# A change to a kernel

A Trainium2 kernel in Tile. Each change is traced through the code before it is run; then its result is given, and at the end why.

## The inputs

From the reference program:

~~~python
D_MODEL = 1024
BATCH = 1
SEQ = 1024
DEPTH = 1
DEC_BATCH = 8
DEC_SEQ = 16
PAST_LEN = 1024
CHUNK = 64
HEAD_DIM = 64
N_HEADS = D_MODEL // HEAD_DIM
N_HEADS_SB = N_HEADS // 2
N_HEADS_CB = N_HEADS - N_HEADS_SB
W_SB = N_HEADS_SB * HEAD_DIM
W_CB = N_HEADS_CB * HEAD_DIM
MIX_WIDTH = W_SB + W_CB
BAND_CHUNKS = 8
BAND = BAND_CHUNKS * CHUNK
REL_MAX = 128
D_FF = -(-8 * D_MODEL // (3 * 256)) * 256
PLE_DIM = 256
QBLOCK = 128
EPS = 1e-6
kernel_name = "hymba_stickbreak_chunkband_stream_step"
_drawn_inputs = setup_inputs
def setup_inputs(seed: int = 0) -> dict:
    key = jax.random.key(seed)
    ks = jax.random.split(key, 24)
    n = jax.random.normal
    f = jnp.float32
    lb = min(BAND, PAST_LEN)
    return {
        "x_prompt": n(ks[0], (BATCH, SEQ, D_MODEL), f),
        "x_sample": n(ks[1], (DEC_BATCH, DEC_SEQ, D_MODEL), f),
        "p_prompt": n(ks[2], (DEPTH, BATCH, SEQ, PLE_DIM), f),
        "p_sample": n(ks[3], (DEPTH, DEC_BATCH, DEC_SEQ, PLE_DIM), f),
        "cache_sb_k": n(ks[4], (DEPTH, DEC_BATCH, PAST_LEN, N_HEADS_SB, HEAD_DIM), f),
        "cache_sb_v": n(ks[5], (DEPTH, DEC_BATCH, PAST_LEN, N_HEADS_SB, HEAD_DIM), f),
        "cache_cb_k": n(ks[6], (DEPTH, DEC_BATCH, lb, N_HEADS_CB, HEAD_DIM), f),
        "cache_cb_v": n(ks[7], (DEPTH, DEC_BATCH, lb, N_HEADS_CB, HEAD_DIM), f),
        "g_mix": 1.0 + 0.05 * n(ks[8], (DEPTH, D_MODEL), f),
        "w_in": n(ks[9], (DEPTH, D_MODEL, 3 * MIX_WIDTH), f) * D_MODEL ** -0.5,
        "rel_table": 0.5 * n(ks[10], (DEPTH, 2 * REL_MAX + 1, N_HEADS_CB), f),
        "g_out_sb": 1.0 + 0.05 * n(ks[11], (DEPTH, W_SB), f),
        "g_out_cb": 1.0 + 0.05 * n(ks[12], (DEPTH, W_CB), f),
        "w_out": n(ks[13], (DEPTH, MIX_WIDTH, D_MODEL), f) * MIX_WIDTH ** -0.5,
        "g_ffn": 1.0 + 0.05 * n(ks[14], (DEPTH, D_MODEL), f),
        "w_gate": n(ks[15], (DEPTH, D_MODEL, D_FF), f) * D_MODEL ** -0.5,
        "w_up": n(ks[16], (DEPTH, D_MODEL, D_FF), f) * D_MODEL ** -0.5,
        "w_down": n(ks[17], (DEPTH, D_FF, D_MODEL), f) * D_FF ** -0.5,
        "g_ple": 1.0 + 0.05 * n(ks[18], (DEPTH, D_MODEL), f),
        "w_ple_gate": n(ks[19], (DEPTH, D_MODEL, D_MODEL), f) * D_MODEL ** -0.5,
        "w_ple_proj": n(ks[20], (DEPTH, PLE_DIM, D_MODEL), f) * PLE_DIM ** -0.5,
        "g_final": 1.0 + 0.05 * n(ks[21], (D_MODEL,), f),
    }
def setup_inputs(seed=0):
    import zlib
    import numpy as np
    out = dict(_drawn_inputs(seed))
    spreads = {}
    factors = {'g_ple': 21.545}
    for name, (base, spread) in spreads.items():
        noise = np.random.default_rng([zlib.crc32(name.encode()), seed]).standard_normal(out[name].shape)
        drawn = base * np.exp(spread * noise) if base else spread * noise
        out[name] = __import__('jax').numpy.asarray(drawn.astype(out[name].dtype))
    for name, factor in factors.items():
        out[name] = (out[name] * factor).astype(out[name].dtype)
    return out
~~~

## The kernel

This version passes the check below. Parts that the changes do not touch are left out, as marked.

~~~python
from contextlib import ExitStack
from itertools import zip_longest
import numpy as np
import concourse.bacc as _bacc
import concourse.bass as bass
import concourse.tile as tile
from concourse import mybir
from concourse._compat import with_exitstack
from concourse.bass_utils import run_bass_kernel_spmd as _run
from concourse.masks import make_identity
F32 = mybir.dt.float32
F32R = mybir.dt.float32r
BF16 = mybir.dt.bfloat16
AF = mybir.ActivationFunctionType
ALU = mybir.AluOpType
AX = mybir.AxisListType
PSUM = bass.MemoryType.PSUM
DRAM = bass.MemoryType.DRAM
P = 128
D = 1024
KT = 8
NP = 8
NT = 9
HD = 64
DFF = 2816
EPS = 1e-6
NEG = -1e30
LATE = 2
SKEW = 2
R2 = 1.2
LAG, RAWS, PT = 5, 7, 2
VLAG, AHEAD = (2, 1), 2
# ... lines 33 to 70 left out
):
    nc = tc.nc
    V, A, G, T = nc.vector, nc.scalar, nc.gpsimd, nc.tensor
    cst = ctx.enter_context(tc.tile_pool(name="cst", bufs=1))
    dram = ctx.enter_context(tc.tile_pool(name="dram", bufs=1, space=DRAM))
    ident = cst.tile([P, P], F32, name="ident")
    make_identity(nc, ident)
    identb = cst.tile([P, P], BF16, name="identb")
    V.tensor_copy(identb, ident)
    maskb = cst.tile([P, P], BF16, name="maskb")
# ... lines 81 to 83 left out
    nhalf = cst.tile([P, 16], F32, name="nhalf")
    V.memset(nhalf, -0.5)
    g_out = cst.tile([P, KT], F32, name="g_out")
    zero = cst.tile([P, P], F32, name="zero")
# ... lines 88 to 91 left out
    ]
    y_tok = [y_prompt[0, t * P : (t + 1) * P, :] for t in range(NP)] + [y_sample.rearrange("b i d -> (b i) d")]
    def mm3(out, ah, al, bh, bl, start, stop):
        T.matmul(out, lhsT=ah, rhs=bh, start=start, stop=False)
        T.matmul(out, lhsT=ah, rhs=bl, start=False, stop=False)
        T.matmul(out, lhsT=al, rhs=bh, start=False, stop=stop)
    def sub(eng, out, a, hi):
        eng.tensor_tensor(out, a, hi.bitcast(F32), op=ALU.subtract)
    def rstd_of(pool, ss, n, scale, tag):
        r = pool.tile([P, n], F32, name="r_" + tag, tag="r_" + tag)
        V.tensor_scalar(r[:, :n], ss, scale, EPS, op0=ALU.mult, op1=ALU.add)
        G.tensor_tensor(r[:, :n], r[:, :n], nhalf[:, :n], op=ALU.pow)
        return r
    def load_row(pool, src, tag):
        t_ = pool.tile([P, D], F32, name="row_" + tag, tag=tag)
        nc.sync.dma_start(t_, src.broadcast_to([P, D]))
        return t_
    class Chunks:
        def __init__(self, pool, pre, width, raws, pairs, raw_width=None):
            self.pool, self.pre, self.width, self.raws, self.pairs = pool, pre, width, raws, pairs
            self.raw_width = raw_width or width
        def raw(self, src, k, n):
            r = self.pool.tile([P, self.raw_width], F32, name=self.pre + "raw", tag=self.pre + "raw", bufs=self.raws)
            v = r[:, : k * n].rearrange("p (k n) -> p k n", k=k)
            nc.sync.dma_start(v, src)
            return v
        def pair(self, k, n):
            out = []
            for part in ("hi", "lo"):
                t_ = self.pool.tile([P, self.width], F32R, name=self.pre + part, tag=self.pre + part, bufs=self.pairs)
                out.append(t_[:, : k * n].rearrange("p (k n) -> p k n", k=k))
            return out
        def parts(self, v, k, n, cuts, eng=None):
            h, l = self.pair(k, n)
            s = k // cuts
            for i in range(cuts):
                o = slice(i * s, (i + 1) * s)
                A.copy(h[:, o], v[:, o])
                sub(eng or G, l[:, o], v[:, o], h[:, o])
            return h, l
        def load(self, src, k, n, cuts=2):
            return self.parts(self.raw(src, k, n), k, n, cuts)
    def cols(w, c, n=256):
        return w[:, c * n : (c + 1) * n].rearrange("(k p) c -> p k c", p=P)
    class Transposed:
        def __init__(self):
            self.t = [[[None, None] for g in range(3)] for n in "hl"]
        def add(self, pool, half, name, gs=range(3)):
            for g in gs:
                for n in range(2):
                    self.t[n][g][half] = pool.tile([P, KT // 2, 384], F32R, name=f"{name}{'hl'[n]}{g}{half}")
        def rows(self, g, k):
            return [self.t[n][g][k // 4][:, k % 4] for n in range(2)]
        def tok(self, t, k):
            g, o = divmod(t, 3)
            return [v[:, o * P : (o + 1) * P] for v in self.rows(g, k)]
        def dst(self, t, half):
            g, o = divmod(t, 3)
            return [self.t[n][g][half][:, :, o * P : (o + 1) * P] for n in range(2)]
    class Halves:
        def __init__(self, pool):
            self.b = [[[pool.tile([P, 4, 512], F32R, name=f"hT{k}{n}{x}") for x in "hl"] for k in range(2)]
                      for n in range(2)]
            self.last = [pool.tile([P, KT, P], F32R, name="hT8" + x) for x in "hl"]
        def rows(self, n, k):
            return [v[:, k % 4] for v in self.b[n][k // 4]]
        def tok(self, t, k):
            if t == NP:
                return [v[:, k] for v in self.last]
            return [v[:, (t % 4) * P : (t % 4 + 1) * P] for v in self.rows(t // 4, k)]
        def dst(self, t, half):
            if t == NP:
                return [v[:, half * 4 : half * 4 + 4] for v in self.last]
            return [v[:, :, (t % 4) * P : (t % 4 + 1) * P] for v in self.b[t // 4][half]]
    def transposed(pst, h, hT, t):
        for half in range(2):
            dh, dl = hT.dst(t, half)
            pt = pst.tile([P, 512], F32, name="pt", tag="T")
            for j in range(4):
                c = (half * 4 + j) * P
                T.transpose(pt[:, j * P : (j + 1) * P], h[:, c : c + P], ident)
            pv = pt.rearrange("p (k n) -> p k n", k=4)
            A.copy(dh, pv)
            sub(V, dl, pv, dh)
    def normed(pool, x, g_row, t, bufs=2):
        h = pool.tile([P, D], F32, name="hrow", tag="hrow", bufs=bufs)
        ss = pool.tile([P, 1], F32, name="ss", tag="ss")
        A.activation(h, x, AF.Square, accum_out=ss)
        r = rstd_of(pool, ss, 1, 1.0 / D, "n")
        V.scalar_tensor_tensor(h, x, r[:, 0:1], g_row, op0=ALU.mult, op1=ALU.mult)
        return h
    qkT = [[[dram.tile([4, P, NT * P], F32, name=f"{nm}T{g}{n}") for n in "hl"] for nm in "qk"] for g in range(2)]
    vhl = [dram.tile([2, NT * P, 512], F32, name=f"v{g}") for g in range(2)]
    mixp = [dram.tile([P, NP, P], F32, name=f"mixp{i}") for i in range(7)]
    proj = dram.tile([NT * P, D], F32, name="proj")
    resid = dram.tile([NT * P, D], F32, name="resid")
    x1d = dram.tile([NT * P, D], F32, name="x1d")
    actd = [dram.tile([P, 2, NT * P], F32, name=f"act{i}") for i in range(DFF // 256)]
    actsd = [dram.tile([P, 3, 512], F32, name=f"acts{i}") for i in range(DFF // 256 - 1)]
    mixs = [dram.tile([P, 512], F32, name=f"mixs{i}") for i in range(2)]
    kv_prompt = {(0, 1): sb_k_p, (0, 2): sb_v_p, (1, 1): cb_k_p, (1, 2): cb_v_p}
    kv_sample = {(0, 1): sb_k_s, (0, 2): sb_v_s, (1, 1): cb_k_s, (1, 2): cb_v_s}
    def qkv(ch, hT, stg, keyp, first, second):
        def parts(n, src, scale=1.0):
            both = stg.tile([P, 2, 384], F32R, name="sq", tag="sq")
            hl = [both[:, x, :n] for x in range(2)]
            if scale == 1.0:
                A.copy(hl[0], src)
                sub(V, hl[1], src, hl[0])
            else:
                A.activation(hl[0], src, AF.Copy, scale=scale)
                V.scalar_tensor_tensor(hl[1], src, scale, hl[0].bitcast(F32), op0=ALU.mult, op1=ALU.subtract)
            return [x.bitcast(F32) for x in hl]
        def parts_out(grp, w, c, lo, n, src):
            hl = parts(n, src, (1.0, (1 - 2 * grp) * HD**-0.5)[w == 0])
            for x in range(2):
                nc.sync.dma_start(qkT[grp][w][x][c, :, lo : lo + n], hl[x])
        def rows_of(t, wts):
            ps_ = ps["o"].tile([P, 256], F32, name="ps", tag="O")
            for k in range(KT):
                mm3(ps_, *hT.tok(t, k), wts[0][:, k], wts[1][:, k], k == 0, k == KT - 1)
            return ps_
        def last_tile(grp, w, c, wts):
            st = stg.tile([P, 3, 256], F32, name="st", tag="st", bufs=2)[:, 0]
            A.copy(st, rows_of(NP, wts))
            if w:
                nc.sync.dma_start(kv_sample[grp, w][0, :, :, c * 4 : c * 4 + 4, :].rearrange("b i h d -> (b i) (h d)"), st)
            yield
            pt = ps["t"].tile([P, 256], F32, name="pt", tag="T")
            for pr in range(2):
                T.transpose(pt[:, pr * P : (pr + 1) * P], st[:, pr * P : (pr + 1) * P], ident)
            hl = parts(256, pt, (1.0, (1 - 2 * grp) * HD**-0.5)[w == 0])
            for x in range(2):
                nc.sync.dma_start(qkT[grp][w][x][c * 2 : c * 2 + 2, :, NP * P :].rearrange("c p n -> p c n"),
                                  hl[x].rearrange("p (c n) -> p c n", c=2))
        def columns(grp, w, c, wts):
            last = last_tile(grp, w, c, wts)
            if w == 0 and grp:
                last = iter(())
                yield from last_tile(grp, w, c, wts)
            for n in range(2):
                for pr in range(2):
                    m = slice(pr * P, (pr + 1) * P)
                    ps_ = ps["o"].tile([P, 512], F32, name="ps", tag="O")
                    for k in range(KT):
                        mm3(ps_, wts[0][:, k, m], wts[1][:, k, m], *hT.rows(n, k), k == 0, k == KT - 1)
                        if k == 3:
                            yield
                    kept_ = w and (n or not grp)
                    if kept_:
                        u = keyp["p"].tile([P, 512], F32, name="u", tag="u", bufs=3)
                        (V.tensor_copy if pr else A.copy)(u, ps_)
                    for o in (0, 256):
                        parts_out(grp, w, c * 2 + pr, n * 512 + o, 256, ps_[:, o : o + 256])
                    yield
                    if kept_:
                        pt = ps["t"].tile([P, 512], F32, name="pt", tag="T")
                        for t in range(4):
                            T.transpose(pt[:, t * P : (t + 1) * P], u[:, t * P : (t + 1) * P], ident)
                        st = keyp["p"].tile([P, 512], F32, name="kn", tag="kn", bufs=3)
                        (A.copy if pr else V.tensor_copy)(st, pt)
                        first_row = n * 512 - grp * 512
                        nc.sync.dma_start(
                            kv_prompt[grp, w][0, 0, first_row : first_row + 512, c * 4 + pr * 2 : c * 4 + pr * 2 + 2, :]
                            .rearrange("(t p) h d -> p t (h d)", p=P),
                            st.rearrange("p (t m) -> p t m", t=4))
            yield from last
        def others(grp, w, c, wts, gs):
            for g in gs:
                st = stg.tile([P, 3, 256], F32, name="st", tag="st", bufs=2)
                for o in range(3):
                    ps_ = rows_of(g * 3 + o, wts)
                    (V.tensor_copy if o % 2 else A.copy)(st[:, o], ps_)
                    yield
                if w == 1:
                    for pr in range(2):
                        pt = ps["t"].tile([P, 384], F32, name="pt", tag="T")
                        for o in range(3):
                            T.transpose(pt[:, o * P : (o + 1) * P], st[:, o, pr * P : (pr + 1) * P], ident)
                        parts_out(grp, 1, c * 2 + pr, g * 384, 384, pt)
                else:
                    for o in range(3):
                        sv = stg.tile([P, 2, 384], F32R, name="sv", tag="sq").rearrange("p a b -> p (a b)")[:, :512]
                        sv = sv.rearrange("p (h x d) -> p h x d", h=4, x=2)
                        flat = st[:, o].rearrange("p (h d) -> p h d", d=HD)
                        A.copy(sv[:, :, 0, :], flat)
                        sub(G, sv[:, :, 1, :], flat, sv[:, :, 0, :])
                        tok = slice((g * 3 + o) * P, (g * 3 + o + 1) * P)
                        nc.sync.dma_start(vhl[grp][c, tok, :], sv.bitcast(F32).rearrange("p h x d -> p (h x d)"))
                first = 4 if grp else 0
                ts_ = [t for t in range(g * 3, g * 3 + 3) if first <= t < NP]
                if ts_:
                    lo, hi = ts_[0], ts_[-1] + 1
                    nc.sync.dma_start(
                        kv_prompt[grp, w][0, 0, (lo - first) * P : (hi - first) * P, c * 4 : c * 4 + 4, :]
                        .rearrange("(t p) h d -> p t (h d)", p=P),
                        st[:, lo - g * 3 : hi - g * 3],
                    )
                if g == 2:
                    nc.sync.dma_start(
                        kv_sample[grp, w][0, :, :, c * 4 : c * 4 + 4, :].rearrange("b i h d -> (b i) (h d)"),
                        st[:, 2],
                    )
        loads = [(0, 1, 0), (0, 1, 1), (0, 0, 0), (0, 0, 1), (0, 2, 0), (0, 2, 1),
                 (1, 1, 0), (1, 1, 1), (1, 2, 0), (1, 2, 1), (1, 0, 0), (1, 0, 1)]
        ready = {}
        def load(i, cuts=2):
            if i < len(loads):
                grp, w, c = loads[i]
                ready[loads[i]] = ch.load(cols(w_in[0], (grp * 3 + w) * 2 + c), KT, 256, cuts)
        ready[loads[0]] = first
        for i, (grp, w, c) in enumerate(loads):
            if (grp, w, c) == (0, 2, 1):
                continue
            wts = ready[grp, w, c]
            if i == 0:
                for n, _ in enumerate(others(grp, w, c, wts, range(3))):
                    if n == 6:
                        ready[loads[1]] = ch.parts(second, KT, 256, 2)
# ... lines 311 to 322 left out
    def decode(grp, ch, dk):
# ... lines 324 to 328 left out
        def fetch(i):
            kind, n, c = seq[i]
            src = ((cache_sb_k, cache_cb_k) if kind == "k" else (cache_sb_v, cache_cb_v))[grp]
            src = src[0, n, c * 256 : (c + 1) * 256]
            raws[i] = ch.raw(src.rearrange("(n p) h d -> p n (h d)", p=P), 2, 512)
# ... lines 334 to 336 left out
        odd = dk.tile([P, 2], F32, name="odd")
        nc.sync.dma_start(odd, consts[:, 0:2])
        if grp == 0:
            causal = dk.tile([P, 16], F32, name="causal")
            nc.sync.dma_start(causal, consts[:, 2:18])
            causalb = dk.tile([P, 16], BF16, name="causalb")
            V.tensor_scalar(causalb, causal, -NEG, NEG, op0=ALU.mult, op1=ALU.add)
        else:
            bias = dk.tile([P, 528], F32, name="bias")
# ... lines 346 to 348 left out
        for what in "qk":
            for x in range(2):
                t_ = dk.tile([P, 4, P], F32, name=f"s{what}{x}", tag="slo" if x else f"s{what}", bufs=1)
                nc.sync.dma_start(t_, qkT[grp]["qk".index(what)][x][:, :, NP * P :].rearrange("c p n -> p c n"))
                parts.setdefault(what, []).append(t_)
            G.tensor_tensor(parts[what][0], parts[what][0], parts[what][1], op=ALU.add)
        new_q, new_k = parts["q"][0], parts["k"][0]
        sv = dk.tile([P, 2, 4, 2, HD], F32R, name="sv")
        nc.sync.dma_start(sv.bitcast(F32).rearrange("p c h x d -> p c (h x d)"),
                          vhl[grp][:, NP * P :, :].rearrange("c p n -> p c n"))
        new_v = dk.tile([P, 2, 4, HD], F32, name="nv")
# ... lines 360 to 362 left out
        qbd = [dk.tile([P, 4, 32], F32, name=f"qbd{i}") for i in range(2)]
# ... lines 364 to 366 left out
        def prepare(i):
# ... lines 368 to 375 left out
            if c == 0:
# ... lines 377 to 380 left out
                st["w"] = dk.tile([P, nkc * 256 + 16], F32, name="wdec", tag="w", bufs=3)
                if grp == 0:
                    st["keep"] = dk.tile([P, nkc * 256 + 16], F32, name="keep", tag="keep", bufs=2)
                st["mx"] = None
            kT = dk.tile([P, 4, 272], F32, name="kT", tag="kT", bufs=AHEAD + 1)
            for m in range(2):
                pt = ps["t"].tile([P, 512], F32, name="pt", tag="T")
# ... lines 388 to 393 left out
        def flip(srcs):
            pt = ps["d"].tile([P, 512], F32, name="pt", tag="T")
            for i, src in enumerate(srcs):
                T.transpose(pt[:, i * P : (i + 1) * P], src, ident)
            wt = dk.tile([P, 3, P], F32, name="wt", tag="wt", bufs=3)[:, : len(srcs)]
            A.copy(wt, pt[:, : len(srcs) * P].rearrange("p (n m) -> p n m", m=P))
            return wt
        def scores(st, c, kT, _):
# ... lines 402 to 405 left out
            sc = ps["s"].tile([P, 512], F32, name="sdec", tag="S")[:, :nk]
# ... lines 407 to 416 left out
            else:
                mx = dk.tile([P, 1], F32, name="mx", tag="mx", bufs=4)
# ... lines 419 to 421 left out
        def weights(st):
# ... lines 423 to 430 left out
            else:
                w, mx = st["w"], st["mx"]
                sm = dk.tile([P, 1], F32, name="sm", tag="sm", bufs=3)
                rs = dk.tile([P, 1], F32, name="rs", tag="rs", bufs=3)
# ... lines 435 to 437 left out
            wn = dk.tile([P, P], F32, name="wn", tag="wn", bufs=2)
# ... lines 439 to 442 left out
        def outputs(st, c, v, wt):
            blocks = [v[:, n] for n in range(2)]
            if c == 0:
                st["acc"] = ps["a"].tile([P, 2, HD], F32, name="acc", tag="A")
                blocks = [new_v] + blocks
            acc = st["acc"].rearrange("p a d -> p (a d)")
            for i, x in enumerate(blocks):
                for pr in range(4):
                    T.matmul(acc[pr * 32 : pr * 32 + 32], lhsT=wt[:, i, pr * 32 : pr * 32 + 32],
                             rhs=x[:, pr * P : (pr + 1) * P], start=(c == 0 and i == 0),
                             stop=(c == nkc - 1 and i == len(blocks) - 1))
        def finish(st):
            b, acc = st["b"], st["acc"]
            own = odd
            if st["rs"] is not None:
                own = dk.tile([P, 2], F32, name="own", tag="own", bufs=2)
                V.tensor_scalar(own, odd, st["rs"], None, op0=ALU.mult)
            ss = dk.tile([P, 1], F32, name="ssd", tag="ssd", bufs=2)
            on = dk.tile([P, 64], F32, name="on", tag="on", bufs=2)
            ow = dk.tile([P, 64], F32, name="ow", tag="ow", bufs=2)
# ... lines 463 to 469 left out
        for pieces in zip_longest(ks, vs):
            n = sum(x is not None for x in pieces)
            steps.append(range(at, at + n))
            at += n
        yield
# ... lines 475 to 491 left out
    def attention(ap_, ps, lag):
        def prepare(p8):
            grp, pr = divmod(p8, 4)
            st = {"pr": pr, "grp": grp}
            if grp:
                st["rs"] = ap_.tile([P, 2, NP], F32, name="rsum", tag="rsum", bufs=2)
            return st
        def head(st, hh):
            grp, pr = st["grp"], st["pr"]
            hs = slice(hh * 64, hh * 64 + 64)
            (qh, ql), (kh, kl) = [[qkT[grp][w][x][pr] for x in range(2)] for w in range(2)]
            qk = ap_.tile([P, 3 * D], F32R, name="qk", tag="qk", bufs=2)
            for j, parts in enumerate(((qh, ql), (kh, kh), (kl, kl))):
                for i in range(2):
                    nc.sync.dma_start(qk[i * 64 : i * 64 + 64, j * D : (j + 1) * D].bitcast(F32), parts[i][hs, :D])
            st[hh] = dict(zip(("qq", "kkh", "kkl"), (qk[:, j * D : (j + 1) * D] for j in range(3))))
            if st["grp"] and (pr or hh or "early" in ps):
                bias(st, hh)
        def values(st, hh):
            grp, pr = st["grp"], st["pr"]
            vk = ap_.tile([P, D], F32R, name="vk", tag="vk", bufs=2)
            hc = ((pr % 2) * 2 + hh) * P
            nc.sync.dma_start(
                vk.bitcast(F32).rearrange("p (t n) -> p t n", t=NP),
                vhl[grp][pr // 2, : NP * P, hc : hc + P].rearrange("(t p) n -> p t n", p=P),
            )
            st[hh]["v"] = vk.rearrange("p (t x d) -> p t x d", t=NP, x=2)
        def bias(st, hh):
            if st["pr"] or hh:
                toep = ap_.tile([P, (8 - hh * 2) * P], F32, name="toep", tag=f"keep{1 + hh}")[:, :640]
            else:
                toep = ps["early"].tile([P, 640], F32, name="toep", tag="toep", bufs=1)
# ... lines 524 to 531 left out
        def scores(st, hh, t):
# ... lines 533 to 537 left out
            w = ap_.tile([P, (t + 1) * P], F32, name="w", tag=f"wa{t}")[:, :n]
            if not grp:
                keep = ap_.tile([P, (7, 8, 6)[t % 3] * P], F32, name="keep", tag=f"keep{t % 3}")[:, :n]
# ... lines 541 to 543 left out
            for lo, hi in ((0, cut), (cut, n)):
                if lo == hi:
                    break
                sc = ps["s"].tile([P, 512], F32, name="S", tag="S")[:, : hi - lo]
                kc = slice(kb0 * P + lo, kb0 * P + hi)
                diag = not grp and hi == n
                T.matmul(sc, lhsT=hd["qq"][:, qs], rhs=hd["kkh"][:, kc], start=True, stop=False)
                T.matmul(sc, lhsT=hd["qq"][:, qs], rhs=hd["kkl"][:, kc], start=False, stop=not diag)
                if diag:
                    T.matmul(sc[:, hi - lo - P :], lhsT=identb, rhs=maskb, start=False, stop=True)
                if not grp:
                    A.activation(w[:, lo:hi], sc, AF.Sigmoid)
                    A.activation(keep[:, lo:hi], sc, AF.Sigmoid, scale=-1.0)
                else:
                    m = ap_.tile([P, 1], F32, name="mxp", tag="mxp", bufs=6)
                    V.tensor_tensor_reduce(w[:, lo:hi], sc, hd["toep"][:, 640 - n + lo : 640 - n + hi], 1.0,
                                           3e38 if mx is None else mx, ALU.add, ALU.min, accum_out=m)
                    mx = m
            if not grp:
                rev = keep[:, ::-1]
                V.tensor_tensor_scan(rev, rev, zero[:, 0:1].to_broadcast([P, n]), 1.0, op0=ALU.mult, op1=ALU.add)
                kept.append(G.tensor_tensor(w[:, : n - 1], w[:, : n - 1], keep[:, 1:], op=ALU.mult))
            else:
                A.activation(w, w, AF.Exp, bias=mx, scale=-1.0, accum_out=st["rs"][:, hh, t : t + 1])
            return w
        def flip(st, hh, t, w):
# ... lines 570 to 573 left out
            if t % 2 == 0:
                st["wt"] = [ap_.tile([P, 6 + g % 2 * 2, 256], F32R, name=f"wt{n}", tag=f"wta{n}{g % 2}") for n in "hl"]
            wth, wtl = st["wt"]
            nb = t + 1 - kb0
            for c0 in range(0, nb, 4):
                c1 = min(c0 + 4, nb)
                pt = ps["t"].tile([P, 512], F32, name="pt", tag="T")
# ... lines 581 to 588 left out
        def outputs(st, hh, g, wt):
# ... lines 590 to 593 left out
            po = ps["t"].tile([P, 512], F32, name="po", tag="T")
# ... lines 595 to 605 left out
            if g == 0:
                st["ob"] = ap_.tile([P, D], F32, name="ob", tag="ob", bufs=1)
            A.copy(st["ob"][:, g * 256 : g * 256 + 256], po[:, :256])
        def turn(st, hh):
            if hh == 0:
                st["osb"] = ap_.tile([P, NP, P], F32, name="osb", tag="osb", bufs=1)
                st["ss"] = ap_.tile([P, 2, NP], F32, name="sso", tag="sso", bufs=2)
            own = st["osb"][:, :, hh * HD : (hh + 1) * HD]
            for g in range(2):
                pt = ps["t"].tile([P, 512], F32, name="pt", tag="T")
# ... lines 616 to 640 left out
        def run(p8s):
            units = [(pr, hh, t) for pr in p8s for hh in range(2) for t in range(NP)]
            ws, wts = {}, {}
            for i in range(len(units) + lag + 4):
# ... lines 645 to 650 left out
                        elif pr < 7:
                            st[pr + 1] = prepare(pr + 1)
                            if pr != 3:
                                head(st[pr + 1], 0)
                    elif (pr, hh, t) == (3, 1, 6):
                        head(st[pr + 1], 0)
                    ws[i] = scores(st[pr], hh, t)
                j = i - lag
                if 0 <= j < len(units):
                    pr, hh, t = units[j]
                    wts[j] = flip(st[pr], hh, t, ws.pop(j))
                k = j - 2
                if 0 <= k < len(units):
                    pr, hh, t = units[k]
                    wt = wts.pop(k)
                    if t % 2:
                        outputs(st[pr], hh, t // 2, wt)
                m = k - 1
                if 0 <= m < len(units) and units[m][2] == NP - 1:
                    turn(st[units[m][0]], units[m][1])
                    if units[m][1]:
                        finish(st[units[m][0]])
                        done.append(units[m][0])
                yield
        st, done = {0: prepare(0)}, []
        head(st[0], 0)
        return run, st, done
    left, right = ExitStack(), ExitStack()
    ps = {}
    def pool(stack, name, side, bufs=1):
        return stack.enter_context(tc.tile_pool(name=name, bufs=bufs, side=side, reuse_waits="tile"))
    def banks(stack, side, **n):
        for k, m in n.items():
            ps[k] = stack.enter_context(
                tc.tile_pool(name=f"ps_{k}_{len(pool_names)}", bufs=m, space=PSUM, side=side, reuse_waits="tile")
            )
            pool_names.append(k)
    pool_names = []
    def advance(main, side, ratio, steps=None):
        due, n = 0.0, 0
        while steps is None or n < steps:
            if next(main, "end") == "end":
                break
            n += 1
            due += ratio
            while due >= 1.0:
                due -= 1.0
                next(side, None)
        return n
    ch = Chunks(pool(ctx, "w1", "left"), "w", 2048, 1, 2)
    hp = pool(right, "h1", "right")
    stg = pool(right, "stg", "right", 2)
    first, start = ExitStack(), ExitStack()
    banks(right, "right", o=2)
    banks(start, "left", t=4, g=1)
    hT = Halves(hp)
    all_engines = {getattr(mybir.EngineType, e) for e in ("PE", "Activation", "DVE", "Pool", "SP")}
    with tc.tile_pool(name="x1", bufs=2, side="right") as xp, tc.manual_schedule(engines=all_engines):
        xs = []
        for t in range(NT):
            xs.append(xp.tile([P, D], F32, name="x", tag="x", bufs=NT))
            nc.sync.dma_start(xs[t], x_tok[t])
            if t == 0:
                g1 = xp.tile([1, D], F32, name="g1", bufs=1)
                nc.sync.dma_start(g1, g_mix[0:1, :])
                w0 = ch.pool.tile([P, KT, 256], F32, name="wraw", tag="wraw", bufs=1)
                for i in range(4):
                    nc.sync.dma_start(w0[:, i * 2 : i * 2 + 2], cols(w_in[0], 2)[:, i * 2 : i * 2 + 2])
        ones = xp.tile([1, P], F32, name="ones", bufs=1)
        V.memset(ones, 1.0)
        g_row = ps["g"].tile([P, D], F32, name="g_row")
        for o in (0, 512):
            T.matmul(g_row[:, o : o + 512], lhsT=ones, rhs=g1[:, o : o + 512], start=True, stop=True)
        def row(t):
            return normed(xp, xs[t], g_row, t, 4)
        rows = [row(0)]
        w_first = ch.pair(KT, 256)
        for i in range(4):
            o = slice(i * 2, i * 2 + 2)
            A.copy(w_first[0][:, o], w0[:, o])
            sub(V if i == 3 else G, w_first[1][:, o], w0[:, o], w_first[0][:, o])
        transposed(ps["t"], rows.pop(0), hT, 0)
        rows += [row(1), row(2)]
        keyp, kstack = {}, ExitStack()
        project = qkv(ch, hT, stg, keyp, w_first, ch.raw(cols(w_in[0], 3), KT, 256))
        next(project)
        transposed(ps["t"], rows.pop(0), hT, 1)
        for t in range(2, NT):
            if t + 1 < NT:
                rows.append(row(t + 1))
            transposed(ps["t"], rows.pop(0), hT, t)
            next(project)
    start.close()
    keyp["p"] = pool(kstack, "keys", "right")
    banks(first, "left", t=2, s=1)
    advance(project, None, 0, 42 - (NT - 1))
    for i, g in enumerate((g_out_sb, g_out_cb)):
        nc.sync.dma_start(g_out[:, i * 4 : i * 4 + 4], g.rearrange("o (k p) -> p (o k)", p=P))
    dstack = ExitStack()
    banks(dstack, "right", d=2, a=1)
    dp = pool(first, "dA", "left")
    dec = decode(0, Chunks(dp, "d", 1024, RAWS, 2), dp)
    with tc.manual_schedule(engines={mybir.EngineType.PE}):
        advance(project, dec, R2, 30)
        for _ in dec:
            pass
    first.close()
    dstack.close()
    kstack.close()
    banks(left, "left", s=2, t=4)
    at = pool(left, "at", "left")
    run, pairs, done = attention(at, ps, LAG)
    att = run(range(8))
    advance(project, att, 1.625)
    right.close()
    banks(dstack, "right", d=1, a=1)
    dp = pool(dstack, "dB", "right")
    dec = decode(1, Chunks(dp, "d", 1024, RAWS - 1, 2), dp)
    pp = ps["early"] = pool(dstack, "pp", "right", 2)
    def embed():
        with tc.issue_after(kept[-1].ins):
            wj = ch.load(w_ple_proj[0].rearrange("(k p) c -> p k c", p=P), 2, D)
        def turned(t):
            pn = pp.tile([P, 256], F32, name="pn", tag="pn")
            nc.sync.dma_start(pn, p_tok[t])
            pt = ps["t"].tile([P, 512], F32, name="pt", tag="T")
            for j in range(2):
                T.transpose(pt[:, j * P : (j + 1) * P], pn[:, j * P : (j + 1) * P], ident)
            pT = [pp.tile([P, 2, P], F32R, name=f"pT{n}", tag=f"pT{n}", bufs=PT) for n in "hl"]
            pv = pt[:, :256].rearrange("p (k n) -> p k n", k=2)
            A.copy(pT[0], pv)
            sub(V, pT[1], pv, pT[0])
            return pT
        nxt = turned(0)
        yield
        for t in range(NT):
            pT = nxt
            for c in range(2):
                cs = slice(c * 512, c * 512 + 512)
                ps_ = ps["s"].tile([P, 512], F32, name="pj", tag="S")
                for k in range(2):
                    mm3(ps_, pT[0][:, k], pT[1][:, k], wj[0][:, k, cs], wj[1][:, k, cs], k == 0, k == 1)
                o = pp.tile([P, 512], F32, name="pjo", tag="pjo", bufs=2)
                A.copy(o, ps_)
                nc.sync.dma_start(proj[t * P : (t + 1) * P, cs], o)
                if c == 0 and t + 1 < NT:
                    nxt = turned(t + 1)
                yield
    def chain(*parts):
        for p_ in parts:
            yield from p_
    def along(a, b, ratio, due):
        for _ in a:
            yield
            due += ratio
            while due >= 1.0:
                due -= 1.0
                if next(b, "end") != "end":
                    yield
        yield from b
    next(dec)
    advance(att, dec, 0, 3)
    beside = along(dec, embed(), 1.2, -3.0)
    advance(att, beside, 1.0, 40)
    for _ in beside:
        pass
    dstack.close()
    hT = Transposed()
    hstack = [ExitStack(), ExitStack()]
    for half in (1, 0):
        hT.add(pool(hstack[half], f"h3{half}", "right"), half, "hU")
    mp = pool(dstack, "mp", "right", 2)
    banks(dstack, "right", m=2)
    def fetch_mix(k, g):
        n = min(3, NP - g * 3)
        m = mp.tile([P, 3, P], F32, name="mixn", tag="mixn", bufs=4)
        src = m[:, :n]
        if k < 7:
            nc.sync.dma_start(src, mixp[k][:, g * 3 : g * 3 + n])
        else:
            src = pairs[7]["osb"][:, g * 3 : g * 3 + n]
        if n < 3:
            nc.sync.dma_start(m[:, 2], mixs[k // 4][:, (k % 4) * P : (k % 4 + 1) * P])
        return [src[:, o] if o < n else m[:, 2] for o in range(3)]
    def turn_mix(k, g, srcs):
        pt = ps["m"].tile([P, 384], F32, name="pt", tag="M")
        for o, src in enumerate(srcs):
            T.transpose(pt[:, o * P : (o + 1) * P], src, ident)
        h, l = hT.rows(g, k)
        gk = g_out[:, k : k + 1]
        A.activation(h, pt, AF.Copy, scale=gk)
        V.scalar_tensor_tensor(l, pt, gk, h.bitcast(F32), op0=ALU.mult, op1=ALU.subtract)
    def mix(ks):
        got = []
        for k in ks:
            while k not in done:
                yield
            for g in range(3):
                got.append((k, g, fetch_mix(k, g)))
                if len(got) > 2:
                    turn_mix(*got.pop(0))
                yield
        for x in got:
            turn_mix(*x)
            yield
    def half_out():
        yield from mix(range(4))
        for c in range(2):
            wh, wl = out_weights(0, c)
            for t in range(NT):
                cs = slice(c * 512, (c + 1) * 512)
                xs = mp.tile([P, 512], F32, name="xs", tag="xs", bufs=3)
                nc.sync.dma_start(xs, x_tok[t][:, cs])
                acc = ps["m"].tile([P, 512], F32, name="acc", tag="M")
# ... lines 865 to 869 left out
    def out_weights(grp, c):
        return ch.load(w_out[0, grp * 512 : grp * 512 + 512, c * 512 : (c + 1) * 512].rearrange("(k p) c -> p k c", p=P),
                       4, 512)
    side = chain(half_out(), mix(range(4, 7)))
    advance(att, side, 1.0)
    for _ in side:
        pass
# ... lines 877 to 885 left out
    ps_o = ctx.enter_context(tc.tile_pool(name="p3o", bufs=4, space=PSUM, reuse_waits="tile"))
    ps_t = ctx.enter_context(tc.tile_pool(name="p3t", bufs=4, space=PSUM, reuse_waits="tile"))
    def bank(n=512):
        return ps_o.tile([P, 512], F32, name="ps", tag="O")[:, :n]
    def tbank(n=512):
        return ps_t.tile([P, 512], F32, name="pt", tag="T")[:, :n]
    def form(name):
        return [fp.tile([P, KT // 2, 512], F32R, name=name + n) for n in "hl"]
    h8 = [fp.tile([P, KT, P], F32R, name="h8" + n) for n in "hl"]
    T4, B22, B11, B21, T2, T3, T1 = [form(n) for n in ("T4", "B22", "B11", "B21", "T2", "T3", "T1")]
    g_row = load_row(xg, g_ffn[0:1, :], "grow")
    def gate_up(i):
        return ch.raw(cols((w_gate, w_up)[i % 2][0], i // 2), KT, 256)
    def gate_up_parts(v, eng=None):
        return ch.parts(v, KT, 256, 4, eng)
    raw = gate_up(0)
    def four(v):
        return v.rearrange("p (k n) -> p k n", k=4)
    def fetch(t, half):
        x = xg.tile([P, 512], F32, name="x" + "ab"[half], tag="x" + "ab"[half], bufs=(4, 2)[half])
        nc.sync.dma_start(x, resid[t * P : (t + 1) * P, half * 512 : half * 512 + 512])
        xs[t, half] = x
    def lower(t, half):
        acc = bank()
        for k in range(4):
            mm3(acc, *hT.tok(t, 4 + k), w_b[half][0][:, k], w_b[half][1][:, k], k == 0, k == 3)
        x = xs[t, half]
        V.tensor_tensor(x, x, acc, op=ALU.add)
        nc.sync.dma_start(x1d[t * P : (t + 1) * P, half * 512 : half * 512 + 512], x)
    def normed_halves(t, soon):
        x = [xs.pop((t, half)) for half in range(2)]
        h = xg.tile([P, D], F32, name="hrow", tag="hrow", bufs=1)
        ss = xg.tile([P, 2], F32, name="ss", tag="ss")
# ... lines 919 to 921 left out
        r = xg.tile([P, 1], F32, name="r_n", tag="r_n")
# ... lines 923 to 933 left out
    def spread(t, h):
# ... lines 935 to 939 left out
        if t < 4 or t == NP:
            dst = [[v[:, i * 4 : i * 4 + 4] for v in h8] for i in range(2)] if t == NP else [
                [v[:, :, s] for v in f] for f in (B11, B21)]
            for (hi, lo), p_ in zip(dst, pt):
                A.copy(hi, p_)
                sub(V, lo, p_, hi)
            first_half[t] = pt
            return
        (p0, p1), (q0, q1) = first_half.pop(t - 4), pt
        v, t1 = [four(xg.tile([P, 512], F32, name=nm, tag=nm, bufs=1)) for nm in ("t2", "t1")]
# ... lines 950 to 959 left out
    def product(out, a, b, more=False):
        for k in range(4):
            for n, (x, y) in enumerate(((0, 0), (0, 1), (1, 0))):
                T.matmul(out, lhsT=a[x][:, k], rhs=b[y][:, k], start=(not more and k == 0 and n == 0),
                         stop=(k == 3 and n == 2), skip_group_check=more)
    def quarter(w, k, f):
        return [v[:, k * 4 : k * 4 + 4, f * P : (f + 1) * P] for v in w]
    def decoded(w, e):
        for k in range(KT):
            mm3(e, h8[0][:, k], h8[1][:, k], w[0][:, k], w[1][:, k], k == 0, k == KT - 1)
        return e
    def first(w):
        a = bank()
        product(a, quarter(w, 0, 0), B11)
        u2 = p4.tile([P, 512], F32, name="u2", tag="u2")
        A.copy(u2, a)
        return a, u2
    def sums(v):
        (a11, a12), (a21, a22) = [[v[:, k * 4 : k * 4 + 4, f * P : (f + 1) * P] for k in range(2)] for f in range(2)]
        s1, s2, s3, s4 = [p4.tile([P, 4, P], F32, name=f"s{i}", tag=f"s{i}", bufs=1) for i in (1, 2, 3, 4)]
        V.tensor_tensor(s1, a21, a22, op=ALU.add)
        V.tensor_tensor(s2, s1, a11, op=ALU.subtract)
        V.tensor_tensor(s3, a11, a21, op=ALU.subtract)
        V.tensor_tensor(s4, a12, s2, op=ALU.subtract)
        return s1, s2, s3, s4
    def sum_parts(i, v, eng=G):
        out = [p4.tile([P, 4, P], F32R, name=f"S{i}{n}", tag=f"S{i}{n}", bufs=1) for n in "hl"]
        A.copy(out[0], v[i])
        sub(eng, out[1], v[i], out[0])
        return out
    A.activation(xg.tile([P, 1], F32, name="any", tag="r_n"), nhalf[:, 0:1], AF.Sigmoid)
# ... lines 991 to 993 left out
    with ExitStack() as planned:
        for i in range(NT + SKEW):
# ... lines 996 to 1013 left out
            if rows:
                spread(*rows.pop())
            rows.append((order[j], normed_halves(order[j], j >= NT - 2)))
        hstack[1].close()
        p4 = pool(hstack[0], "ph4", "right", 2)
        s = sums(raw)
        S = {1: sum_parts(1, s, V)}
# ... lines 1021 to 1024 left out
    with tc.tile_pool(name="ph4b", bufs=2, side="right", reuse_waits="tile") as p4b:
        def halved(out, src, other):
            if other is not None:
                V.tensor_tensor(out, other, src, op=ALU.mult)
                return
            t_ = p4b.tile([P, 512], F32, name="tmp", tag="tmp")
            A.activation(t_, src, AF.Sigmoid)
            V.tensor_tensor(out, t_, src, op=ALU.mult)
# ... lines 1033 to 1035 left out
        for i in range(n_chunk):
            up, more = i % 2, i + 1 < n_chunk
            if not up:
                sg = p4b.tile([P, 2, NT * P], F32, name="sg", tag="sg")
                dec8 = p4b.tile([P, 256], F32, name="dec8", tag="dec8", bufs=1)
            u3 = p4.tile([P, 512], F32, name="u3", tag="u3", bufs=1)
# ... lines 1042 to 1062 left out
            if not up:
                t8 = p4b.tile([P, 256], F32, name="t8", tag="t8", bufs=1)
# ... lines 1065 to 1068 left out
            def done(f, n, src):
                out = sg[:, f, tok[n]]
                halved(out, src, out if up else None)
# ... lines 1072 to 1086 left out
            if up:
                su = p4b.tile([P, 3, 512], F32, name="su", tag="su", bufs=1)
# ... lines 1089 to 1106 left out
        def fetch_act(d, f):
            r = sB.tile([P, 2, NT * P], F32, name="actr", tag="actr", bufs=4)
            for x in range(2):
                nc.sync.dma_start(r[:, x], actd[2 * d + x][:, f])
            return r
        def fetch_down(d, f, keep=None):
            src = w_down[0, d * 512 : (d + 1) * 512, :].rearrange("(x f p) c -> f p x c", x=2, f=2)[f]
            if keep is not None:
                return keep(src, 2, D)
            r = sB.tile([P, 2, D], F32, name="wr", tag="wr", bufs=3)
            nc.sync.dma_start(r, src)
            return r
        def fetch_sum(d, i):
            r = sB.tile([P, 2, 512], F32, name="sr", tag="sr", bufs=4)
            for x in range(2):
                nc.sync.dma_start(r[:, x], actsd[2 * d + x][:, i])
            return r
        def raws(d):
            w2 = fetch_down(d, 1, None if d % 2 else ch.raw)
            a2, a1 = fetch_act(d, 1), fetch_act(d, 0)
            w1 = fetch_down(d, 0)
            s2, s1, s4 = [fetch_sum(d, i) for i in (1, 0, 2)]
            return (a1, a2), (s1, s2, s4), (w1, w2)
# ... lines 1130 to 1134 left out
    def act_place(n=D):
        return [sA.tile([P, NT * P], F32R, name="act" + x, tag="act" + x, bufs=4)[:, :n] for x in "hl"]
    def put(pair, i, src, eng=G):
        if pair is None:
            hi, lo = [v.rearrange("p (a b) -> p a b", a=2) for v in act_place()]
        else:
            hi, lo = [v[:, 2 * i : 2 * i + 2] for v in pair]
        A.copy(hi, src)
        sub(eng, lo, src, hi)
        return hi, lo
    def plus(name, a, b, op=ALU.add, out=None, eng=V):
        if out is None:
            out = sC.tile([P, 2, 512], F32, name=name, tag=name, bufs=1)
        tc.keep_in_program_order(eng.tensor_tensor(out, a, b, op=op))
        return out
    def forms(raw):
# ... lines 1151 to 1156 left out
        d8 = [sA.tile([P, 2, 2, P], F32R, name="d8" + n, tag="d8" + n, bufs=1) for n in "hl"]
# ... lines 1158 to 1175 left out
    def times(out, a, b, m, more=False):
        for x in range(2):
            for n, (i, j) in enumerate(((0, 0), (0, 1), (1, 0))):
                T.matmul(out, lhsT=a[i][:, x, m * P : (m + 1) * P], rhs=b[j][:, x],
                         start=(not more and x == 0 and n == 0), stop=(x == 1 and n == 2), skip_group_check=more)
    def onto(t, half, src):
        o = x1[t][:, half * 512 : half * 512 + 512]
        V.tensor_tensor(o, o, src, op=ALU.add)
    def last_tile(d8, f, w, out, first, last):
        for x in range(2):
            mm3(out, d8[0][:, f, x], d8[1][:, f, x], w[0][:, x], w[1][:, x], first and x == 0, last and x == 1)
    nd = ncf // 2
    now = forms(raw0)
    got = next(now)
    x1 = [xr.tile([P, D], F32, name=f"x1_{t}") for t in range(NT)]
    u2 = [xr.tile([P, 512], F32, name=f"v{m}") for m in range(4)]
    def fetch_x1(ts, half):
        for t in ts:
            o = slice(half * 512, half * 512 + 512)
            nc.sync.dma_start(x1[t][:, o], x1d[t * P : (t + 1) * P, o])
    with tc.manual_schedule(engines={mybir.EngineType.SP}):
        fetch_x1((0, 1, 2, 3, 8), 0)
        fetch_x1((4, 5, 6, 7), 1)
# ... lines 1199 to 1201 left out
    for d in range(nd):
        if d:
            ahead = raws(d + 1) if d + 1 < nd else None
        if ahead is None:
            w_last = sB.tile([P, 2, D], F32, name="wr", tag="wr", bufs=3)
            nc.sync.dma_start(w_last, w_down[0, 2 * nd * 256 :, :].rearrange("(f p) c -> p f c", p=P))
            a_last = []
            for f in range(2):
                a_last.append(sB.tile([P, 2, NT * P], F32, name="actr", tag="actr", bufs=4)[:, 0])
                nc.sync.dma_start(a_last[f], actd[2 * nd][:, f])
        A2, W21, A1, W11, d8 = got
        got = next(now)
        for m in range(4):
            b = bank()
# ... lines 1216 to 1218 left out
        for m in range(4):
            m1.append(tbank())
            times(m1[m], A1, W11, m)
            onto(m, 0, m1[m])
# ... lines 1223 to 1226 left out
        S2, T2, S1, T1 = got
        got = next(now)
        for m in range(4):
            times(m1[m], S2, T2, m, True)
# ... lines 1231 to 1235 left out
        for m in range(4):
            m5.append(bank())
            times(m5[m], S1, T1, m)
            onto(4 + m, 1, m5[m])
        S4, W22, W12 = got
        got = next(now)
        for m in range(4):
            times(m5[m], S4, W22, m, True)
# ... lines 1244 to 1249 left out
        if ahead is not None:
            now = forms(ahead)
            got = next(now)
        else:
            w_d = ch.parts(w_last, 2, D, 2, V)
            act = []
            for f in range(2):
                hl = act_place(NT * P)
                A.copy(hl[0], a_last[f])
                sub(G, hl[1], a_last[f], hl[0])
                act.append(hl)
        m7 = []
        for m in range(4):
            m7.append(tbank())
            times(m7[m], S3, T3, m)
            onto(4 + m, 1, m7[m])
# ... lines 1266 to 1272 left out
    def down(w, act, last):
        for t in range(NT):
            s = slice(t * P, (t + 1) * P)
            for half in range(2):
                o = slice(half * 512, half * 512 + 512)
                if t < NP and (t, half) > (3, 1) or t < 4 and half:
                    G.tensor_tensor(x1[t][:, o], x1[t][:, o], u2[t % 4], op=ALU.add)
                ps_ = bank()
                for f in range(2):
                    mm3(ps_, act[f][0][:, s], act[f][1][:, s], w[0][:, f, o], w[1][:, f, o], f == 0, f == 1)
                V.tensor_tensor(x1[t][:, o], x1[t][:, o], ps_, op=ALU.add)
            last(t)
    def gate_weights(c):
        return ch.load(cols(w_ple_gate[0], c), KT, 256, 2)
    p6 = pool(ctx, "ph6", "right", 2)
    ss = [p6.tile([P, 4], F32, name=f"ss{t}", bufs=1) for t in range(NT)]
    def gate(c, w, t):
        o = slice(c * 256, (c + 1) * 256)
        pj = p6.tile([P, 256], F32, name="pj", tag="pj", bufs=4)
        nc.sync.dma_start(pj, proj[t * P : (t + 1) * P, o])
        ps_ = bank(256)
        for k in range(KT):
            mm3(ps_, *hT.tok(t, k), w[0][:, k], w[1][:, k], k == 0, k == KT - 1)
        sg = p6.tile([P, 256], F32, name="sgp", tag="sgp")
        A.activation(sg, ps_, AF.Sigmoid)
        V.tensor_tensor(sg, sg, pj, op=ALU.mult)
        (V if c == 3 else G).tensor_tensor(x1[t][:, o], x1[t][:, o], sg, op=ALU.add)
        A.activation(sg, x1[t][:, o], AF.Square, accum_out=ss[t][:, c : c + 1])
    def close(t):
        if t < NT:
            rows.append(normed(p6, x1[t], g_row, t))
        if t == 0:
            return
        h = rows.pop(0)
        for half in range(2):
            pt = tbank()
            for j in range(4):
                c = (half * 4 + j) * P
                T.transpose(pt[:, j * P : (j + 1) * P], h[:, c : c + P], ident)
            dh, dl = hT.dst(t - 1, half)
            A.copy(dh, four(pt))
            sub(V, dl, four(pt), dh)
        if t > LATE:
            gate(0, w_g, t - 1 - LATE)
# ... lines 1317 to 1323 left out
    for c in range(1, 4):
        w_g = gate_weights(c)
        for t in range(NT):
            gate(c, w_g, t)
            if c == 2:
                part = p6.tile([P, 1], F32, name="part", tag="part", bufs=NT)
# ... lines 1330 to 1332 left out
            if c == 3:
                r = p6.tile([P, 1], F32, name="r", tag="r", bufs=4)
# ... lines 1335 to 1339 left out
INPUTS = (
# ... lines 1341 to 1344 left out
OUT_SHAPES = (
# ... lines 1346 to 1349 left out
def _consts():
    c = np.zeros((P, 18), np.float32)
    for h in range(8):
        for i in range(16):
            c[h * 16 + i, h % 2] = 1.0
            c[h * 16 + i, 2 : 2 + i] = 1.0
    return c
def kernel(**inputs):
# ... lines 1358 to 1370 left out
    aps = {
        n: nc.dram_tensor(f"in_{n}", a.shape, mybir.dt.from_np(a.dtype), kind="ExternalInput").ap()
        for n, a in arrays.items()
    }
    outs = [
        nc.dram_tensor(f"out_{i}", s, F32, kind="ExternalOutput").ap() for i, s in enumerate(OUT_SHAPES)
    ]
    with tile.TileContext(nc, schedule_with_timeline_sim=True) as tc:
        tile_hymba_step(tc, *aps.values(), *outs)
    r = _run(nc, [{f"in_{n}": a for n, a in arrays.items()}], core_ids=[0])
    return tuple(r.results[0][f"out_{i}"] for i in range(len(OUT_SHAPES)))
~~~

## The check

Each version is built for the chip and then run in the instruction-level simulator with its race detector on. The run must end, and the outputs must be finite and agree with the reference within bounds. A version can fail by a data race, a semaphore race, a deadlock, NaN or inf, wrong values, a read of memory that it has not written, or a refusal by the build. The simulator fills memory that was never written with NaN and refuses most reads of bytes that still belong to an earlier tile. Tile gives a tile its slot at its first write; tiles of one tag take their slots in the order in which the code first writes them, while other ready work may be reordered; a deadlock over slots is found when the kernel is built. The race detector takes semaphore waits and drains, with what follows from them, as order. Queue order serves between TensorE's matmuls and transposes, except in the row-tile case below; on another engine it does not order a compute instruction's write after an earlier compute instruction's read, whatever the distance. It also counts as data races, when nothing orders them, two engines on one PSUM bank and 32-partition quadrant, reads included; two matmuls from different row tiles of one tiling mode into one bank and quadrant; and two Pool instructions in which different Q7 cores both read or both write the same 16 partitions, the cores being counted from each operand's start partition. A wait on an engine's compute instruction covers its earlier compute instructions. Most reads of SBUF or PSUM bytes last written under another tensor's name are refused, padding included.

## Change 1, to the kernel above

~~~diff
--- before.py
+++ after.py
@@ -191,6 +191,7 @@
     mixs = [dram.tile([P, 512], F32, name=f"mixs{i}") for i in range(2)]
     kv_prompt = {(0, 1): sb_k_p, (0, 2): sb_v_p, (1, 1): cb_k_p, (1, 2): cb_v_p}
     kv_sample = {(0, 1): sb_k_s, (0, 2): sb_v_s, (1, 1): cb_k_s, (1, 2): cb_v_s}
+    stores = []
     def qkv(ch, hT, stg, keyp, first, second):
         def parts(n, src, scale=1.0):
             both = stg.tile([P, 2, 384], F32R, name="sq", tag="sq")
@@ -205,7 +206,7 @@
         def parts_out(grp, w, c, lo, n, src):
             hl = parts(n, src, (1.0, (1 - 2 * grp) * HD**-0.5)[w == 0])
             for x in range(2):
-                nc.sync.dma_start(qkT[grp][w][x][c, :, lo : lo + n], hl[x])
+                stores.append(nc.sync.dma_start(qkT[grp][w][x][c, :, lo : lo + n], hl[x]))
         def rows_of(t, wts):
             ps_ = ps["o"].tile([P, 256], F32, name="ps", tag="O")
             for k in range(KT):
@@ -750,8 +751,12 @@
     banks(dstack, "right", d=2, a=1)
     dp = pool(first, "dA", "left")
     dec = decode(0, Chunks(dp, "d", 1024, RAWS, 2), dp)
+    behind = stores[-9].ins
+    advance(project, None, 0, 1)
+    with tc.issue_after(behind):
+        next(dec)
     with tc.manual_schedule(engines={mybir.EngineType.PE}):
-        advance(project, dec, R2, 30)
+        advance(project, dec, R2, 29)
         for _ in dec:
             pass
     first.close()
~~~

### Trace

1. The diff, hunk by hunk.
 - Hunk 1: a new Python list `stores = []` beside `kv_sample`. It touches no buffer.
 - Hunk 2: `parts_out` keeps each `nc.sync.dma_start(qkT[grp][w][x][c, :, lo : lo + n], hl[x])` in the list. Operands are the same.
 - Hunk 3: `behind = stores[-9].ins`. One project step and the first `next(dec)` leave the PE `manual_schedule`, that `next(dec)` runs under `tc.issue_after(behind)`, and the step count goes from 30 to 29.

2. Is the list long enough, and is the element usable? The first load (0,1,0) runs `others` over three g, with two `parts_out` each and two stores per call, giving 12 entries. Index -9 exists. The passing code takes `.ins` from an instruction's result in `kept[-1].ins`, where `kept` holds returns of `G.tensor_tensor`. `dma_start` also returns a handle, since `.then_inc` chains on it. This closes at once.

3. Which store is `behind`? Project steps before it: one `next(project)` plus t = 2..8 make 8, then 42 - 8 = 34, so 42. `others` yields 9 for three g. `columns` yields 2 for each of four (n, pr), plus 1 in `last_tile`: 9. With 9 steps each for (0,1,0), (0,1,1), (0,0,0), (0,0,1), 36 are used and 6 fall in the value projection, whose stores go to `vhl` and are not listed. The dispatch lines of `qkv` are left out, so this count is an inference. On it the last 16 entries come from (0,0,1): entry 7 of 0..15 is n = 0, pr = 1, o = 256, x = 1, which is `qkT[0][0][1][3, :, 256:512]`.

4. Does the first decode piece read data not yet traced? It reads `qkT[0][..][:, :, NP * P :]` and `vhl[0][:, NP * P :, :]`. Before, `advance(project, dec, R2, 30)` did one project step, due became 1.2, and then one dec step. Now `advance(project, None, 0, 1)` does the one project step and `next(dec)` follows. With ratio 0 the inner loop never runs, so `None` is never passed to `next`. The trace order of these writers and readers is therefore the same, and Tile sees the same reads after writes.

5. How do later trips differ? Before: due after the first trip 0.2, and 30 × 1.2 = 36 dec steps in exact arithmetic. Now: 1 + floor(29 × 1.2 = 34.8) = 35. Project steps are 30 in both. In the middle, trip 5 of the new loop reaches due 6.0 in exact arithmetic; a dec step may fall one project step later. `for _ in dec: pass` drains the rest. Only the interleaving shifts; each dec step keeps its own order and its tags' order.

6. Can the new edge close a cycle? `issue_after` gives each SP instruction of the block a NoSync edge to `behind`. `behind` waits for its `sq` pair, written by `A.copy` or `A.activation` and a V instruction, which wait for a PSUM bank of tag O filled by earlier matmuls. All of these are traced before decode; `sq` and O are first written in code order, so no later tile can take their slots first. The loads of decode write `dA` tiles such as `odd`, `causal`, `sq0`-like names and the raws, none of which `behind` needs. Edges run from later to earlier only. No cycle appears.

7. Does the edge weaken a needed wait? The bytes `[3, :, 256:512]` do not meet `[:, :, 1024:]`, so the decode loads need no data from `behind` itself. The Trainium skill's DMA page says that one queue does not order a read after an earlier write. The loads still need completion waits on the writers of columns 1024 onward, and these come from Tile's own dependencies on the DRAM tiles, which no line removes. The added edge is not relied on for data.

8. Does leaving `manual_schedule` hurt PE? The moved project step issues matmuls into tag O outside the fixed order, as the 34 steps before it did. The first decode piece shows no PE instruction before its `yield`, though some of its lines are left out. PSUM slots and semaphores remain Tile's. Queue order serves between these full-array matmuls.

9. Space and operands: no tile, pool, shape or engine is new, so neither SBUF nor PSUM changes.

10. Weighing: the riskiest access is the decode load of `qkT` and `vhl` columns 1024 onward; it is closed by the project step that still precedes `next(dec)`, with Tile's tracked dependencies. The slot order with `issue_after` is the remaining doubt, and its edges point only backwards. The forecast is a pass.

Verdict before the run: it passes the check (chance of passing: 88 in 100).

### Result

The version passed the check. It also gave the right result on a Trainium2 chip.

## Why change 1 passed

A near version produced NaN or inf:

~~~text
NonfiniteError: v0_85 has 65536 nan elements, 50%
~~~

From that version to this one:

~~~diff
--- before.py
+++ after.py
@@ -752,8 +752,10 @@
     dp = pool(first, "dA", "left")
     dec = decode(0, Chunks(dp, "d", 1024, RAWS, 2), dp)
-    with tc.issue_after(stores[-9].ins):
+    behind = stores[-9].ins
+    advance(project, None, 0, 1)
+    with tc.issue_after(behind):
         next(dec)
     with tc.manual_schedule(engines={mybir.EngineType.PE}):
-        advance(project, dec, R2, 30)
+        advance(project, dec, R2, 29)
         for _ in dec:
             pass
~~~

The easiest break is tracing the first decode piece too early. It loads `sv` from `vhl[grp][:, NP * P :, :]`, and Tile makes a load wait only for writers already traced. In `others`, the stores to `vhl[grp][c, tok, :]` follow the third `yield` of a g, so the step that ends on that yield has not yet issued them; the next project step does.

On the trace's count, 42 steps precede the block, 36 in the four key and query loads and 6 in the values. If those six are the g = 2 rows for both c, the stores for c = 1 come only in step 43. The dispatch lines are left out, so this placement is likely, not printed.

`advance(project, None, 0, 1)` runs that step before `next(dec)`, as the first trip of the old `advance(project, dec, R2, 30)` did.

The near version lacks that line. Its message fits: the load into `sv` reads 2 × 128 × 512 = 131072 elements of `vhl[0]`, and 65536 NaN is exactly one of its two c halves. `vhl[0]` is the DRAM tile with `name=f"v{g}"`, thus `v0`, so `v0_85` names the source of that load; the later SBUF tile `v0` of `u2` has only 65536 elements in all.

`issue_after` could not help: its NoSync edge points to a `qkT` store of columns 256 to 511, which says nothing about `vhl`. The deciding rule, dependencies in traced order, comes from Tile; the NaN fill from the check's text.

The trace in hindsight. The forecast was right. Step 4 decided it: one project step still comes before `next(dec)`, so the readers of `vhl` and `qkT` are traced after the same writers as before. Step 7 rightly refused to rely on the added edge for data.

The recount holds: 8 + 34 = 42 steps, 9 per load, 16 last entries with entry 7 at columns 256 to 511, 36 decode steps before and 1 + 34 = 35 now in exact arithmetic.

Step 3 rested on the left-out dispatch and step 8 partly on left-out decode lines. Step 4 did not name which store the moved step issues; the near run shows it matters. The result settles the slot-order doubt of step 6 for this build.

To carry over. When a generator's first step is pulled out of an interleaved loop, check that the producer step that used to run before it is still traced first; here the stores come after the producer's `yield`, and a NoSync edge to another store does not replace them.
